# A change to a kernel

A Trainium2 kernel in raw Bass. Each change is traced through the code before it is run; then its result is given, and at the end why.

## The inputs

From the reference program:

~~~python
D_MODEL = 1024
BATCH = 1
SEQ = 512
DEPTH = 4
N_MIXERS = 3
EXPAND = 2
D_INNER = EXPAND * D_MODEL
POOL_WINDOWS = (2, 4, 8, 16)
N_POOL_GROUPS = len(POOL_WINDOWS)
POOL_GROUP = D_INNER // N_POOL_GROUPS
CONV_WIDTH = 3
N_HEADS = 16
QK_NOPE_DIM = 128
QK_ROPE_DIM = 64
V_HEAD_DIM = D_INNER // N_HEADS
Q_LORA_RANK = 384
KV_LORA_RANK = 256
MLA_IN_DIM = Q_LORA_RANK + KV_LORA_RANK + QK_ROPE_DIM + D_INNER
ATTN_SCALE = (QK_NOPE_DIM + QK_ROPE_DIM) ** -0.5
ROPE_BASE = 10000.0
Q_BLOCK = 128
NORM_EPS = 1e-6
MAX_POS_OFFSET = 1024
N_POOL = (DEPTH + 2) // 3
N_CONV = (DEPTH + 1) // 3
N_MLA = DEPTH // 3
DEPTH_2 = 1
HEAD_DIM = 64
SWA_HEADS = 4
SWA_KV_HEADS = 2
SWA_WINDOW = 128
SWA_BLOCK = 128
MOBA_HEADS = 4
MOBA_BLOCK = 256
MOBA_TOPK = 3
MOBA_QCHUNK = 64
DN_HEADS = 4
DN_HEAD_DIM = 128
DN_CONV = 4
DN_CHUNK = 64
D_FF = 2816
FFN_CONV = 3
NEG_INF = -1e30
SWA_Q = SWA_HEADS * HEAD_DIM
SWA_KV = SWA_KV_HEADS * HEAD_DIM
MOBA_W = MOBA_HEADS * HEAD_DIM
def setup_inputs(seed=0):
    out = dict(first_inputs(seed))
    for name, value in second_inputs(seed + 1).items():
        if name != "x":
            out[name + "_2"] = value
    return out
def setup_inputs(seed=0):
    import zlib
    import numpy as np
    out = dict(_drawn_inputs(seed))
    spreads = {}
    factors = {'mla_norm': 8.0,
     'mla_q_norm': 8.0,
     'mla_kv_norm': 8.0,
     'swa_sinks_2': 64.0,
     'ffn_conv_b_2': 3.436}
    for name, (base, spread) in spreads.items():
        noise = np.random.default_rng([zlib.crc32(name.encode()), seed]).standard_normal(out[name].shape)
        drawn = base * np.exp(spread * noise) if base else spread * noise
        out[name] = __import__('jax').numpy.asarray(drawn.astype(out[name].dtype))
    for name, factor in factors.items():
        out[name] = (out[name] * factor).astype(out[name].dtype)
    return out
~~~

## The kernel

This version passes the check below. Parts that the changes do not touch are left out, as marked.

~~~python
import concourse.bass as bass
import concourse.mybir as mybir
from contextlib import ExitStack
F32 = mybir.dt.float32
F32R = mybir.dt.float32r
I32 = mybir.dt.int32
ALU = mybir.AluOpType
ACT = mybir.ActivationFunctionType
AX = mybir.AxisListType
P = 128
S = 512
D = 1024
DI = 2048
DT = D // P
# ... lines 15 to 20 left out
SCALE = (128 + 64) ** -0.5
# ... lines 22 to 47 left out
for _name, _n in (("ident", P), ("swap", P), ("causal", P), ("poolfix", 4 * PAD), ("freq", 2), ("phase", 2),
                  ("eps", 1), ("eps2", 1)):
# ... lines 50 to 75 left out
class Count:
    def __init__(self, start=0):
        self.n, self.i, self.per = start, None, 0
    def up(self, by=1):
        self.n += by
        return self.now()
    def now(self, ahead=0):
        return self.n + ahead if self.i is None else self.i * self.per + (self.n + ahead)
    def enter(self, i, per):
        self.i, self.per, self.first = i, per, self.n
    def leave(self, times):
        assert self.n == self.first + self.per, (self.n, self.first, self.per)
        self.n, self.i = self.first + self.per * times, None
# ... lines 89 to 181 left out
def program(nc, x_in, stream, params_in, consts_in, consts2_in, pos_in, out, phases):
    ctx = ExitStack()
    with ctx:
        def sb(name, shape, dt=F32, on=ctx):
            return on.enter_context(nc.sbuf_tensor(name, shape, dt))
        def sem(name):
            return ctx.enter_context(nc.semaphore(name))
        params = sb("params_sb", [P, NPARAMS])
        consts = sb("consts_sb", [P, NCONSTS])
        ones = sb("ones", [P, P])
        small = sb("small", [P, 16])
        gain_both = sb("gain_both", [P, DT])
        warm = sb("warm", [P, 1])
# ... lines 195 to 218 left out
        rstd = sb("rstd", [P, S])
        std = sb("std", [P, S])
# ... lines 221 to 225 left out
        r_final = prod
# ... lines 227 to 267 left out
        og = sb("og", [P, 2, S], F32, over)
        over.close()
        over = ExitStack()
        mixed = sb("mixed", [P, DT, S], F32, over)
        consts2 = sb("consts2_sb", [P, NCONSTS2], F32, over)
        kb, decay = mixed[:, 0:4, :], mixed[:, 4:8, :]
        l_mat = kb.rearrange("p h (b k) -> p h b k", k=P)
        zc = sb("zc", [P, 4, S], F32, over)
        qf = sb("qf", [P, 4, S], F32, over)
        a_q = sb("a_q", [P, 2, S], F32, over)
        raw = sb("raw", [P, S], F32, over)
        kf = sb("kf", [P, 4, S], F32, over)
        vf = sb("vf", [P, 4, S], F32, over)
        cpad = sb("cpad", [P, 4 + S], F32, over)
        rows = sb("rows", [P, S], F32, over)
        a_kv = sb("a_kv", [P, 2, S], F32, over)
        b_q = sb("b_q", [P, 2, S], F32, over)
        b_k = sb("b_k", [P, 2, S], F32, over)
        b_v = sb("b_v", [P, 2, S], F32, over)
        xt = sb("xt", [P, 4, 4, P], F32, over)
        squares_over = ExitStack()
        squares8 = sb("squares8", [P, 8, S], F32, squares_over)
        squares_over.close()
        vbeta = sb("vbeta", [P, 4, 4, P], F32, over)
        kdec = sb("kdec", [P, 4, 4, P], F32, over)
        reset = sb("reset", [P, S], F32, over)
        state = sb("state", [P, 4, P], F32, over)
        vnew = sb("vnew", [P, S], F32, over)
        cy = sb("cy", [P, 2, S], F32, over)
        cols = sb("cols", [P, 4, 68], F32, over)
        rc = sb("rc", [P, 16], F32, over)
        ceg = sb("ceg", [P, 4, 4], F32, over)
        cbe = sb("cbe", [P, 4, 4], F32, over)
        ckd = sb("ckd", [P, 4, 4], F32, over)
        absy, rn = cy[:, 0, :], cy[:, 1, :]
        egl = sb("egl", [P, 4, 8], F32, over)
        soft = sb("soft", [P, 2, 3, 2], F32, over)
        nega = sb("nega", [P, 1], F32, over)
        over.close()
        proj = ctx.enter_context(nc.psum_tensor("proj", [P, BANKS, S], F32))
        aux = ctx.enter_context(nc.psum_tensor("aux", [P, 4, S], F32))
        loaded = [sem("loaded0"), sem("loaded1")]
        norm_loaded = sem("norm_loaded")
        consts_loaded = sem("consts_loaded")
        x_loaded = [sem(f"x_loaded{h}") for h in range(5)]
        stored = sem("stored")
        stage_free = sem("stage_free")
        hi_done = sem("hi_done")
        slot_free = sem("slot_free")
        taken = sem("taken")
        sq_done = sem("sq_done")
        xh_done = sem("xh_done")
        xl_done = sem("xl_done")
        ssum_done = sem("ssum_done")
# ... lines 322 to 327 stand in the diff
        silu_done = sem("silu_done")
        gate_done = sem("gate_done")
        x_done = sem("x_done")
        pos_loaded = sem("pos_loaded")
        angle_done = sem("angle_done")
        cs_done = sem("cs_done")
        norm_done = sem("norm_done")
        lat_done = sem("lat_done")
        mul_done = sem("mul_done")
        lath_done = sem("lath_done")
        extra_done = sem("extra_done")
        scores_done = sem("scores_done")
        bias_done = sem("bias_done")
        exp_done = sem("exp_done")
        probs_done = sem("probs_done")
        turned = sem("turned")
        pt_done = sem("pt_done")
        pv_done = sem("pv_done")
        og_done = sem("og_done")
        up_done = sem("up_done")
        up_taken = sem("up_taken")
        v_taken = sem("v_taken")
        sums_done = sem("sums_done")
        probs2_done = sem("probs2_done")
        k_rope_in = sem("k_rope_in")
        k_rot_done = sem("k_rot_done")
        ready = sem("ready")
        dve_step = sem("dve_step")
        consts2_loaded = sem("consts2_loaded")
        conv_done = sem("conv_done")
        heads_in = sem("heads_in")
        mix_pe, mix_dve, mix_act = sem("mix_pe"), sem("mix_dve"), sem("mix_act")
        PE_STEP, DVE_STEP, ACT_STEP = (Steps(names) for names in mixer_steps())
        def banks(i):
            return proj[:, i, :] if i < BANKS else aux[:, i - BANKS, :]
        def blocks_of(ap):
            return ap.rearrange("p (b k) -> p b k", k=P)
        def level(l):
            return consts2[:, l * P:l * P + P].unsqueeze(1).broadcast_to([P, 4, P])
        def head_bank(h, i):
            return (aux if i == 0 else proj)[:, h, :]
        def decay_of(h):
            return blocks_of(decay[:, h, :])
        def pair_of(k):
            tl, qb = k // 4, k % 4
            first = max(qb - 1, 0) if tl < 2 else 0
            return tl, qb, first * P, (qb + 1 - first) * P
        def pair_scores(k):
            tl, _, _, w = pair_of(k)
            if tl < 2:
                return aux[:, 2 * (k % 2), :].rearrange("p (t n) -> p t n", t=2)[:, :, 0:w]
            return aux[:, 2 * (k % 2):2 * (k % 2) + 2, 0:w]
        block = ctx.enter_context(nc.Block())
        def par(name, f):
            at = f + PARAMS[name]
            return params[:, bass.ds(at, 1)]
        def con(name, n=1, at=0):
            return consts[:, CONSTS[name] + at:CONSTS[name] + at + n]
# ... lines 386 to 405 left out
        def score_banks(qb, w):
            return aux[:, 2 * (qb % 2):2 * (qb % 2) + 2, 0:w]
# ... lines 408 to 410 left out
        MAXIMUM, BIAS, SUM, INVERSE = range(4)
# ... lines 412 to 440 left out
        def _(pool):
            pool.memset(ones[:, :], 1.0).then_inc(stage_free, RING)
# ... lines 443 to 475 left out
        def _(pe):
            unit, tile = Count(), Count()
            al = Count()
            squares = Count()
            def products(bank, blocks, rhs, first_wait=None, hold=False):
                if bank is None:
                    o = aux[:, 0, :]
# ... lines 483 to 543 left out
            def stats():
                if two_sums[0]:
                    pe.wait_ge(both_done, 1)
                    pe.matmul(aux[:, 1, :], ones[:, :], ssum_gain[:, :], start=True, stop=True).then_inc(stat_done, 1)
                    squares.up(DT)
                pe.wait_ge(ssum_done, squares.up(DT))
                pe.matmul(aux[:, 0, :], ones[:, :], ssum[:, :], start=True, stop=True).then_inc(stat_done, 1)
            def latent_attention():
# ... lines 552 to 556 left out
                pe.matmul(aux[:, 0, :], ones[:, :], ssum[:, :], start=True, stop=True).then_inc(stat_done, 1)
                pe.wait_ge(norm_done, 2)
                pe.matmul(aux[:, 1, :], ones[:, :], sum_kv[:, :], start=True, stop=True).then_inc(stat_done, 1)
# ... lines 560 to 563 left out
                pe.matmul(aux[:, 2, :], con("swap", P), q_sin[:, :], start=True, stop=True).then_inc(extra_done, 1)
# ... lines 565 to 568 left out
                def up(stationary_blocks, latent, at=0):
                    j = next(ups)
                    kind, ends, _ = UP_TILES[j]
                    if j < 2:
                        pe.wait_ge(taken, tile.now(1 + j))
                    up_free(pe, j)
                    pe.wait_ge(stage_free, unit.now(1 + RING))
                    o, slot = up_bank(j), unit.n % RING
                    for b in range(stationary_blocks):
                        cols, k = slice((at + b) * P, (at + b + 1) * P), latent + b
                        pe.matmul(o, w_hi[:, slot, cols], lat_h[:, k, :], start=(b == 0), stop=False)
                        pe.matmul(o, w_hi[:, slot, cols], lat_l[:, k, :], start=False, stop=False)
                        mm = pe.matmul(o, w_lo[:, slot, cols], lat_h[:, k, :], start=False, stop=(b == stationary_blocks - 1))
                    if ends is None:
                        mm.then_inc(up_done, 1)
                    else:
                        mm.then_inc(slot_free, 1)
                        unit.up()
# ... lines 587 to 590 left out
                def swap_up():
                    j = next(ups)
                    up_free(pe, j)
                    pe.matmul(up_bank(j), con("swap", P), q_sin[:, :], start=True, stop=True).then_inc(up_done, 1)
# ... lines 595 to 623 left out
                def turn(p, qb):
                    for h in (1, 0):
                        pe.wait_ge(probs2_done if h else probs_done, 4 * p + qb + 1)
                        for kb in range(qb + 1):
                            keys = slice(kb * P, kb * P + P)
                            mm = pe.transpose(score_banks(qb, S)[:, h, keys], pr[:, qb % 2, h, keys], con("ident", P))
# ... lines 630 to 720 left out
            def per_block(h, b, stationary, moving, turn=False):
                for blk in range(4):
                    o = blocks_of(head_bank(h, b))[:, blk, :]
                    if turn:
                        mm = pe.transpose(o, moving(blk), con("ident", P))
# ... lines 726 to 731 left out
            def delta_products():
                tiles(2)
                pe.wait_ge(heads_in, 20)
                for h in HEADS:
                    made(pe.matmul(head_bank(h, 0), ones[:, :], squares8[:, h, :], start=True, stop=True), ("ssk", h))
                tiles(1)
                for h in HEADS:
                    pe.wait_ge(mix_act, ACT_STEP["sk", h])
                    made(pe.matmul(head_bank(h, 0), ones[:, :], squares8[:, 4 + h, :], start=True, stop=True), ("ssq", h))
# ... lines 741 to 848 left out
            def turn(k):
                if 1 <= k <= PAIRS:
# ... lines 851 to 855 left out
                    for t in range(2):
                        for kb_ in range(w // P):
                            mm = pe.transpose(banks(2 + t)[:, kb_ * P:kb_ * P + P],
                                              probs[:, k % 2, t, kb_ * P:kb_ * P + P], con("ident", P))
# ... lines 860 to 876 left out
            def hybrid_mixer():
# ... lines 878 to 881 left out
                for blk in range(4):
                    if blk >= 2:
                        pe.wait_ge(mix_act, ACT_STEP["avc", blk - 2])
                    for i, v in enumerate((a_kv[:, 1, :], b_v[:, 0, :], b_v[:, 1, :])):
                        mm = pe.transpose(banks(4 * (blk % 2) + 1)[:, i * P:i * P + P], v[:, blk * P:blk * P + P], con("ident", P))
# ... lines 887 to 889 left out
                for c in range(CHUNKS):
# ... lines 891 to 895 left out
                    if c % 2:
                        pe.wait_ge(mix_act, max(ACT_STEP["osq", c // 2], ACT_STEP["mc", 2 * c - 2]))
                        for h in HEADS:
                            col = 3 * P + 4 * (c // 2) + h
                            mm = pe.matmul(banks(1)[:, col:col + 1], osq[:, c // 2 % 2, h, :], ones[:, 0:1],
                                           start=True, stop=True, skip_group_check=True)
                        made(mm, ("osum", c // 2))
                    values(2 * c + 1)
                for k in (PAIRS, PAIRS + 1):
                    attend(k)
                    turn(k)
                    values(k)
                pe.wait_ge(mix_dve, DVE_STEP["orc"])
                for blk in range(4):
                    mm = pe.transpose(banks(0)[0:4, blk * P:blk * P + P], rc[:, blk * 4:blk * 4 + 4], con("ident", P))
                made(mm, "ornt")
                pe.wait_ge(mix_dve, DVE_STEP["orn"])
                for h in HEADS:
                    made(pe.matmul(banks(4 + h), consts[0:4, CONSTS["ident"] + h:CONSTS["ident"] + h + 1]
                                   .broadcast_to([4, P]), rn[0:4, :], start=True, stop=True), ("ob", h))
            pe.wait_ge(stage_free, RING)
            if phases[0] == "final":
                stats()
            for n, ph in enumerate(phases):
                if ph.startswith("pool"):
                    project_in(IT)
                    with Rolled(pe, 4, {unit: 12, tile: 8}) as g:
                        for t in range(4):
                            products(tile.n % BANKS, 8, of_x)
                        for t in range(4):
                            products(tile.n % BANKS, 4, lambda c: (act_h[:, g * 4 + (4 + c), :], act_l[:, g * 4 + (4 + c), :]),
                                     (lambda c: pe.wait_ge(al_done, al.n + IT)) if t == 0 else None)
                    project_out(IT, 4, al.n + IT)
                    al.up(2 * IT)
                if ph == "conv":
                    project_in(4 * IT)
                    project_out(IT, 4, al.n)
                    al.up(IT)
                if ph == "mla":
                    latent_attention()
                    al.up(IT)
                if ph == "mixer":
                    hybrid_mixer()
                    two_sums[0] = False
                    project_out(DT, 2, al.n)
                    al.up(DT)
                    stats()
                if ph == "ffn":
                    project_in(2 * FT)
                    project_out(FT, 6, al.n)
                    al.up(FT)
                    stats()
                if split_after(n):
                    x_norms[0] += 1
                    side_by_side[0] = phases[n + 1] in GROUPED
                    two_sums[0] = two_norms(n)
        @block.scalar
        def _(act):
            unit, tile = Count(), Count()
            sqs, hs, stds, als, prods, silus, gates, xs = (Count() for _ in range(8))
            def his(n):
                for _ in range(n):
                    u = unit.n
                    pair = (u // 2) % 2
                    value = 16 * (u // RING + 1)
                    if unit.i is not None:
                        value = unit.i * (unit.per // RING * 16) + value
                    act.wait_ge(loaded[pair], value)
                    act.wait_ge(slot_free, unit.now(1))
                    act.activation(w_hi[:, u % RING, :], w_stage[:, u % RING, :], ACT.Copy).then_inc(hi_done, 1)
                    unit.up()
            def square(of, gain=1.0):
                if sqs.n > 1:
                    act.wait_ge(ssum_done, sqs.now() - 1)
                act.activation(sq[:, sqs.n % 2, :], of, ACT.Square, scale=gain).then_inc(sq_done, 1)
                sqs.up()
            def residual_tile(f, gain, twice=False):
                square(x[:, f, :])
                if twice:
                    square(x[:, f, :], par("final_norm", f))
                if gain:
                    operand_hi(f, gain, twice)
            def operand_hi(f, gain, twice=False):
                act.activation(xh[:, f, :], x[:, f, :], ACT.Identity,
                               scale=gain_both[:, bass.ds(f, 1)] if twice else par(gain, f)).then_inc(xh_done, 1)
                hs.up()
# ... lines 982 to 998 stand in the diff
                        his(per_tile)
                        act.wait_ge(taken, tile.up() + BANKS)
                        residual_tile(i * 4 + t, gain, twice)
                deviation(ahead, twice)
            def out_tiles_of_y(per_tile):
                with Rolled(act, DT // 4, {unit: 4 * per_tile, tile: 4, sqs: 4}):
                    for t in range(4):
                        his(per_tile)
                        act.wait_ge(slot_free, unit.now())
                        square(proj[:, tile.n % BANKS, :])
                        tile.up()
                deviation(False)
            def updated_tiles(gain, ahead):
                for f in range(DT):
                    act.wait_ge(x_done, xs.up())
                    residual_tile(f, gain)
                    if ahead and f >= DT - 4:
                        his(1)
                deviation(False)
            def operand(slot, wait, value):
                act.wait_ge(wait, value)
                act.activation(act_h[:, slot, :], prod[:, :], ACT.Copy).then_inc(ah_done, 1)
            def latent_attention():
                act.dma_start(pos_i[:, :], pos_in).then_inc(pos_loaded, 16)
                for t in range(5):
                    his(2)
                    act.wait_ge(taken, tile.up() + BANKS)
                    square(lat[:, t, :])
                his(2)
                tile.up()
                for bank, n, to in ((0, 384, std), (1, 256, std_kv)):
                    stds.up()
                    act.wait_ge(stat_done, stds.n)
                    act.activation(to[:, :], aux[:, bank, :], ACT.Sqrt, bias=con("eps"), scale=1.0 / n).then_inc(std_done, 1)
                his(2)
                for f in range(5):
                    if f in (1, 3):
                        his(2)
                    act.wait_ge(mul_done, f + 1)
                    gain_f = par("q_norm", f) if f < 3 else par("kv_norm", f - 3)
                    act.activation(lat_h[:, f, :], lat[:, f, :], ACT.Identity, scale=gain_f).then_inc(lath_done, 1)
                his(2)
                for t in range(IT):
                    if t >= 4:
                        his(2)
                    act.wait_ge(taken, tile.up() + BANKS)
                    act.activation(zs[:, t, :], zs[:, t, :], ACT.Silu).then_inc(silu_done, 1)
                    silus.up()
                    if t == 8:
                        for i, table in enumerate((cs, sn)):
                            act.wait_ge(angle_done, i + 1)
                            act.activation(table[:, :], angle[:, i, :], ACT.Sin).then_inc(cs_done, 1)
                assert unit.n == attention_unit + 4
# ... lines 1052 to 1056 left out
                def expo(p, qb):
# ... lines 1058 to 1061 left out
                    for h in range(2):
                        e = act.activation(pr[:, qb % 2, h, 0:w], score_banks(qb, w)[:, h, :], ACT.Exp,
                                           bias=stat(BIAS, qb)[:, h:h + 1], scale=SCALE, accum_out=stat(SUM, qb)[:, h:h + 1])
# ... lines 1065 to 1107 left out
            def hybrid_mixer():
                act.dma_start(consts2[:, :], consts2_in).then_inc(consts2_loaded, 16)
                ins = Count()
# ... lines 1111 to 1136 left out
                made(act.activation(raw[0:4, :], raw[0:4, :], ACT.Tanh, scale=0.5), "tanh")
                made(act.activation(absy[32:36, :], absy[32:36, :], ACT.Exp, scale=-1.0), "e1")
                made(act.activation(absy[32:36, :], absy[32:36, :], ACT.Ln, bias=ones[32:36, 0:1]), "ln")
                made(act.activation(nega[32:36, :], params[32:36, PARAMS["a_log"]:PARAMS["a_log"] + 1], ACT.Exp), "nega")
                his_of(1)
                for h in HEADS:
                    act.wait_ge(mix_pe, PE_STEP["ssk", h])
                    made(act.activation(squares8[:, h, :], head_bank(h, 0), ACT.Sqrt, bias=con("eps")), ("sk", h))
                his_of(1)
                for h in HEADS:
                    act.wait_ge(mix_pe, PE_STEP["ssq", h])
                    made(act.activation(squares8[:, 4 + h, :], head_bank(h, 0), ACT.Sqrt, bias=con("eps")), ("sq", h))
# ... lines 1149 to 1153 left out
                made(act.activation(ceg[:, :, :], cols[:, :, 32:36], ACT.Exp), "cexp")
                his_of(2)
                act.wait_ge(mix_dve, DVE_STEP["cd"])
                made(act.activation(ckd[:, :, :], ckd[:, :, :], ACT.Exp), "ckd")
                for h in HEADS:
                    act.wait_ge(mix_dve, DVE_STEP["dt", h])
                    made(act.activation(egl[:, h, :], head_bank(h, 0)[:, CHUNK - 1::CHUNK], ACT.Exp), ("egl", h))
                    made(act.activation(decay[:, h, :], decay[:, h, :], ACT.Exp), ("edt", h))
                his_of(1)
                for h in HEADS:
                    act.wait_ge(mix_pe, PE_STEP["vt", h])
                    for blk in range(4):
                        ins = act.activation(vbeta[:, h, blk, :], head_bank(h, 0)[:, blk * P:blk * P + P], ACT.Copy,
                                             scale=cols[:, blk, h:h + 1])
                    made(ins, ("vb", h))
                his_of(1)
                for h in HEADS:
                    act.wait_ge(mix_dve, DVE_STEP["kbe", h])
                    for blk in range(4):
                        ins = act.activation(kdec[:, h, blk, :], head_bank(h, 0)[:, blk * P:blk * P + P], ACT.Copy,
                                             scale=ckd[:, blk, h:h + 1])
# ... lines 1175 to 1179 left out
                for h in HEADS:
                    act.wait_ge(mix_pe, PE_STEP["bg2", h])
                    made(act.activation(eg[:, h, :, :], blocks_of(head_bank(h, 1)), ACT.Exp), ("eg", h))
# ... lines 1183 to 1186 left out
                for h in HEADS:
                    act.wait_ge(mix_pe, PE_STEP["wt", h])
                    made(act.activation(vf[:, h, :], head_bank(h, 0), ACT.Copy, scale=-1.0), ("nw", h))
# ... lines 1190 to 1192 left out
                def attend(k):
                    if k < PAIRS:
                        tl, qb, first, w = pair_of(k)
                        act.wait_ge(mix_dve, DVE_STEP["mx", k])
                        for t in range(2):
                            e = act.activation(probs[:, k % 2, t, 0:w], pair_scores(k)[:, t, :], ACT.Exp,
                                               bias=soft[:, k % 2, 0, t:t + 1], accum_out=soft[:, k % 2, 1, t:t + 1])
                        if tl < 2:
                            e = act.activation(soft[:, k % 2, 2, :], soft[:, k % 2, 2, :], ACT.Exp)
# ... lines 1202 to 1235 left out
                made(act.activation(rc[:, :], banks(1)[:, 3 * P:3 * P + 16], ACT.Sqrt, bias=con("eps"), scale=1.0 / P), "osqrt")
# ... lines 1237 to 1244 left out
            act.activation(warm[:, :], ones[:, 0:1], ACT.Square)
# ... lines 1246 to 1294 left out
                if ph == "mla":
                    latent_attention()
                    out_tiles(4, nxt, ahead, twice)
                if ph == "mixer":
                    hybrid_mixer()
                    out_tiles_of_y(2)
                    if nxt:
                        updated_tiles(nxt, ahead)
                if ph == "ffn":
                    def gated(f, units=4):
                        his(units)
                        tile.up(2)
                        act.wait_ge(gate_done, gates.up())
                        act.activation(yg[:, 0, :], yg[:, 0, :], ACT.Gelu_apprx_tanh).then_inc(silu_done, 1)
                        silus.up()
                        operand(f, prod_done, prods.up())
                    gated(0, 2)
                    gated(1, 2)
                    with Rolled(act, FT // 2 - 1, {unit: 8, tile: 4, gates: 2, silus: 2, prods: 2}) as i:
                        for t in range(2):
                            gated(i * 2 + (2 + t))
                    out_tiles_of_y(6)
        @block.vector
        def _(dve):
            unit, tile, step = Count(), Count(), Count()
            sqs, hs, stds, prods, als, silus, gates, xs = (Count() for _ in range(8))
            def link(ins):
                ins.then_inc(dve_step, 1)
                dve.wait_ge(dve_step, step.up())
            def bank(n_units):
                unit.up(n_units)
                dve.wait_ge(slot_free, unit.now() + RING)
                return proj[:, tile.n % BANKS, :]
            def take(ins):
                ins.then_inc(taken, 1)
                dve.wait_ge(taken, tile.up() + BANKS)
            def add_square(total=ssum):
                dve.wait_ge(sq_done, sqs.up())
                dve.tensor_tensor(total[:, :], total[:, :], sq[:, (sqs.n - 1) % 2, :], ALU.add).then_inc(ssum_done, 1)
                dve.wait_ge(ssum_done, sqs.now())
            def residual_tile(f, gain, twice=False):
                add_square()
                if twice:
                    add_square(ssum_gain)
                if gain:
                    operand_lo(f, gain, twice)
            def operand_lo(f, gain, twice=False):
                dve.wait_ge(xh_done, hs.up())
                dve.scalar_tensor_tensor(xl[:, f, :], x[:, f, :], gain_both[:, bass.ds(f, 1)] if twice else par(gain, f),
                                         xh[:, f, :].bitcast(F32), ALU.mult, ALU.subtract).then_inc(xl_done, 1)
            def deviation(twice=False):
                if twice:
                    dve.scalar_tensor_tensor(ssum_gain[:, :], ssum[:, :], EPS, ssum_gain[:, :],
# ... lines 1348 to 1354 stand in the diff
                    return
                stds.up()
# ... lines 1357 to 1363 stand in the diff
                    link(dve.tensor_tensor(gain_both[:, :], params[:, PARAMS["final_norm"]:PARAMS["final_norm"] + DT],
                                           params[:, PARAMS[gain]:PARAMS[gain] + DT], ALU.mult))
                with Rolled(dve, DT // 4, {unit: 4 * per_tile, tile: 4, sqs: 8 if twice else 4, hs: 4 if gain else 0}) as i:
                    for t in range(4):
                        f = i * 4 + t
                        take(dve.tensor_tensor(x[:, f, :], bank(per_tile), x[:, f, :], ALU.add))
                        residual_tile(f, gain, twice)
                deviation(twice)
            def out_tiles_of_y(per_tile, post):
                with Rolled(dve, DT // 4, {unit: 4 * per_tile, tile: 4, sqs: 4}) as i:
                    for t in range(4):
                        b = bank(per_tile)
                        add_square()
                        take(dve.tensor_scalar(y[:, i * 4 + t, :], b, par(post, i * 4 + t), None, ALU.mult))
                deviation()
            def add_normed(gain):
                for f in range(DT):
                    link(dve.tensor_tensor(y[:, f, :], y[:, f, :], rstd[:, :], ALU.mult))
                    dve.tensor_tensor(x[:, f, :], x[:, f, :], y[:, f, :], ALU.add).then_inc(x_done, 1)
                    dve.wait_ge(x_done, xs.up())
                    if gain and f:
                        residual_tile(f - 1, gain)
                if gain:
                    residual_tile(DT - 1, gain)
                if gain:
                    deviation()
            def rest(slot):
                als.up()
                dve.wait_ge(ah_done, als.now())
                dve.tensor_tensor(act_l[:, slot, :], prod[:, :], act_h[:, slot, :].bitcast(F32),
                                  ALU.subtract).then_inc(al_done, 1)
                dve.wait_ge(al_done, als.now())
            def angles(i):
                freq, phase = con("freq", 1, i), con("phase", 1, i)
                if i == 0:
                    dve.wait_ge(pos_loaded, 16)
                link(dve.tensor_copy(turns[:, :], pos_i[:, :]))
                link(dve.tensor_scalar(angle[:, i, :], turns[:, :], freq, None, ALU.mult))
                link(dve.tensor_scalar(turns_i[:, :], angle[:, i, :], phase, 1.0 / TWO_PI, ALU.add, ALU.mult))
                link(dve.tensor_copy(turns[:, :], turns_i[:, :]))
                for part in TWO_PI_PARTS:
                    link(dve.scalar_tensor_tensor(angle[:, i, :], turns[:, :], -part, angle[:, i, :], ALU.mult, ALU.add))
                link(dve.tensor_scalar(angle[:, i, :], angle[:, i, :], phase, 3.1415925, ALU.add, ALU.min))
                dve.tensor_scalar(angle[:, i, :], angle[:, i, :], -3.1415925, None, ALU.max).then_inc(angle_done, 1)
                dve.wait_ge(angle_done, i + 1)
            def latent_attention():
                for t in range(5):
                    take(dve.tensor_tensor(lat[:, t, :], bank(2), rstd[:, :], ALU.mult))
                    dve.wait_ge(sq_done, sqs.up())
                    total = ssum if t < 3 else sum_kv
                    if t == 3:
                        dve.tensor_copy(total[:, :], sq[:, (sqs.n - 1) % 2, :]).then_inc(ssum_done, 1)
                    else:
# ... lines 1417 to 1421 left out
                take(dve.tensor_tensor(tk[:, :], bank(2), rstd[:, :], ALU.mult))
                for part, fs in enumerate((range(3), range(3, 5))):
                    stds.up()
                    dve.wait_ge(std_done, stds.n)
                    link(dve.reciprocal(rlat[:, :], (std_kv if part else std)[:, :]))
# ... lines 1427 to 1435 left out
                for t in range(IT):
                    take(dve.tensor_tensor(zs[:, t, :], bank(2), rstd[:, :], ALU.mult))
# ... lines 1438 to 1444 left out
                    if t == 13:
                        dve.wait_ge(extra_done, 1)
                        dve.tensor_tensor(k_rot[:, :], k_rot[:, :], aux[:, 2, :], ALU.add).then_inc(k_rot_done, 1)
                        dve.wait_ge(k_rot_done, 1)
                assert unit.n == attention_unit
                ups, taken_ups = iter([j for j, (kind, _, _) in enumerate(UP_TILES) if kind != "v"]), Count()
# ... lines 1451 to 1467 left out
                def row_max(p, qb):
# ... lines 1469 to 1471 left out
                    link(dve.tensor_tensor(diagonal, diagonal, con("causal", P).unsqueeze(1).broadcast_to([P, 2, P]), ALU.add))
                    link(dve.tensor_reduce(stat(MAXIMUM, qb), score_banks(qb, w), AX.X, ALU.max))
                    dve.tensor_scalar(stat(BIAS, qb), stat(MAXIMUM, qb), -SCALE, None, ALU.mult).then_inc(bias_done, 1)
                def normalise(p, qb):
# ... lines 1476 to 1479 left out
                    dve.reciprocal(stat(INVERSE, qb), stat(SUM, qb)).then_inc(sums_done, 1)
# ... lines 1481 to 1531 left out
            def hybrid_mixer():
# ... lines 1533 to 1536 left out
                def conv_tile(n, f):
                    take(dve.tensor_tensor(cpad[:, 3:3 + S], bank(2), rstd[:, :], ALU.mult))
# ... lines 1539 to 1550 left out
                take(dve.tensor_tensor(raw[:, :], bank(2), rstd[:, :], ALU.mult))
# ... lines 1552 to 1559 left out
                def take_tile():
                    to, i, scale = next(rest_tiles)
                    take(dve.scalar_tensor_tensor(to[:, i, :], bank(2), scale, rstd[:, :], ALU.mult, ALU.mult))
                def normed(to, h, lengths, name, step):
                    dve.wait_ge(mix_act, ACT_STEP[step, h])
                    link(dve.reciprocal(lengths, lengths))
# ... lines 1566 to 1625 left out
                for h in HEADS:
# ... lines 1627 to 1629 left out
                    made(dve.scalar_tensor_tensor(xt[:, h, :, :], xt[:, h, :, :], -1.0,
                                                  con("ident", P).unsqueeze(1).broadcast_to([P, 4, P]),
# ... lines 1632 to 1639 left out
                for h in HEADS:
                    made(dve.tensor_tensor(e_mat[:, h, :, :], l_mat[:, h, :, :], level(1), ALU.mult), ("e1", h))
                for h in HEADS:
                    dve.wait_ge(mix_act, ACT_STEP["eg", h])
                    made(dve.tensor_tensor(blocks_of(qf[:, h, :]), blocks_of(qf[:, h, :]), eg[:, h, :, :], ALU.mult), ("qd", h))
                for l in range(1, LEVELS):
                    if l < LEVELS - 1:
                        for h in HEADS:
                            dve.wait_ge(mix_pe, PE_STEP[f"y{l}", h])
                            made(dve.tensor_tensor(e_mat[:, h, :, :], l_mat[:, h, :, :], level(l + 1), ALU.mult), (f"e{l + 1}", h))
                    for h in HEADS:
                        dve.wait_ge(mix_pe, PE_STEP[f"p{l}", h])
                        if l < LEVELS - 1:
                            link(dve.tensor_tensor(x_mat[:, h, :, :], x_mat[:, h, :, :], blocks_of(head_bank(h, 1)),
                                                   ALU.subtract))
                        made(dve.tensor_tensor(xt[:, h, :, :], xt[:, h, :, :], blocks_of(head_bank(h, 0)),
                                               ALU.subtract), (f"xt{l}", h))
                for i, slope in enumerate(SLOPES_SWA + SLOPES_MOBA):
                    ins = dve.tensor_scalar(slope_ident[:, i, :], con("ident", P), -slope, None, ALU.mult)
                made(ins, "slopes")
                def attend(k):
                    if 1 <= k <= PAIRS:
                        n = k - 1
                        tl, qb, first, w = pair_of(n)
                        sums = soft[:, n % 2, 1, :]
                        dve.wait_ge(mix_act, ACT_STEP["ex", n])
                        if tl < 2:
                            link(dve.tensor_tensor(sums, sums, soft[:, n % 2, 2, :], ALU.add))
                        link(dve.reciprocal(sums, sums))
                        for t in range(2):
                            ins = dve.tensor_scalar(probs[:, n % 2, t, 0:w], probs[:, n % 2, t, 0:w], sums[:, t:t + 1], None, ALU.mult)
                        made(ins, ("nr", n))
                    if k < PAIRS:
                        tl, qb, first, w = pair_of(k)
                        nmax, rest_of = soft[:, k % 2, 0, :], soft[:, k % 2, 2, :]
                        dve.wait_ge(mix_pe, PE_STEP["s", k])
                        link(dve.tensor_reduce(nmax, pair_scores(k), AX.X, ALU.max))
                        if tl < 2:
                            sinks = params[:, PARAMS["sinks"] + 2 * tl:PARAMS["sinks"] + 2 * tl + 2]
                            link(dve.tensor_tensor(nmax, nmax, sinks, ALU.max))
                            link(dve.tensor_scalar(nmax, nmax, -1.0, None, ALU.mult))
                            made(dve.tensor_tensor(rest_of, nmax, sinks, ALU.add), ("mx", k))
                        else:
                            made(dve.tensor_scalar(nmax, nmax, -1.0, None, ALU.mult), ("mx", k))
                for c in range(CHUNKS):
                    attend(2 * c)
                    if c < CHUNKS - 1:
                        dve.wait_ge(mix_pe, PE_STEP["su", c])
                        for h in HEADS:
                            if c:
                                ins = dve.scalar_tensor_tensor(state[:, h, :], state[:, h, :], egl[:, h, c:c + 1],
                                                               banks(0)[:, h * P:h * P + P], ALU.mult, ALU.add)
                            else:
                                ins = dve.tensor_copy(state[:, h, :], banks(0)[:, h * P:h * P + P])
# ... lines 1694 to 1700 stand in the diff
                for k in (PAIRS, PAIRS + 1):
                    attend(k)
                dve.wait_ge(mix_act, ACT_STEP["osqrt"])
                made(dve.reciprocal(rc[:, :], rc[:, :]), "orc")
                def lo_of_mixed(k):
                    als.up()
                    dve.wait_ge(ah_done, als.now())
                    dve.tensor_tensor(act_l[:, k, :], mixed[:, k, :], act_h[:, k, :].bitcast(F32),
                                      ALU.subtract).then_inc(al_done, 1)
                for k in range(2):
                    lo_of_mixed(k)
                dve.wait_ge(mix_pe, PE_STEP["ornt"])
                made(dve.tensor_copy(rn[0:4, :], banks(0)[0:4, :]), "orn")
                for k in range(2, 4):
                    lo_of_mixed(k)
                for h in HEADS:
                    dve.wait_ge(mix_pe, PE_STEP["ob", h])
                    link(dve.scalar_tensor_tensor(mixed[:, 4 + h, :], mixed[:, 4 + h, :], par("dn_norm", 0), banks(4 + h),
                                                  ALU.mult, ALU.mult))
                    made(dve.tensor_tensor(mixed[:, 4 + h, :], mixed[:, 4 + h, :], zc[:, h, :], ALU.mult), ("on", h))
                    if h:
                        lo_of_mixed(3 + h)
                lo_of_mixed(7)
            dve.memset(ssum[:, :], 0.0).then_inc(taken, BANKS)
            dve.memset(std[:, :], 0.0).then_inc(slot_free, RING)
            dve.wait_ge(taken, BANKS)
            dve.wait_ge(slot_free, RING)
            dve.memset(rstd[:, :], 0.0).then_inc(ready, 1)
            dve.wait_ge(ready, 1)
            for f in range(DT):
                operand_lo(f, NORM_OF[phases[0]])
            for f in range(DT):
                add_square()
            deviation()
            for n, ph in enumerate(phases):
                nxt = NORM_OF[phases[n + 1]] if split_after(n) else None
                twice = split_after(n) and two_norms(n)
                if ph in GROUPED:
                    dve.wait_ge(slot_free, unit.now() + RING + TOGETHER * 2)
                if ph.startswith("pool"):
                    link(dve.memset(upad[:, :, 0:PAD], 0.0))
                    for g, w in enumerate(WINDOWS):
                        for t in range(4):
                            u = upad[:, t % 2, :]
                            take(dve.tensor_tensor(u[:, PAD:PAD + S], bank(2), rstd[:, :], ALU.mult))
                            link(dve.tensor_tensor_scan(wsum[:, :], u[:, PAD:PAD + S], u[:, PAD - w:PAD - w + S],
                                                        0.0, ALU.add, ALU.subtract))
                            link(dve.tensor_tensor(wsum[:, 0:PAD], wsum[:, 0:PAD], con("poolfix", PAD, PAD * g),
                                                   ALU.mult))
                            dve.scalar_tensor_tensor(prod[:, :], wsum[:, :], 1.0 / w, u[:, PAD:PAD + S],
                                                     ALU.mult, ALU.subtract).then_inc(prod_done, 1)
                            dve.wait_ge(prod_done, prods.up())
                            rest(4 + 4 * g + t)
                    with Rolled(dve, 4, {unit: 12, tile: 8, silus: 4, als: 4}) as g:
                        for t in range(4):
                            take(dve.tensor_tensor(z4[:, t, :], bank(2), rstd[:, :], ALU.mult))
# ... lines 1757 to 1763 left out
                if ph == "conv":
                    link(dve.memset(qpad[:, 0:2], 0.0))
                    with Rolled(dve, IT, {unit: 8, tile: 4, silus: 1, als: 1, prods: 1, step: 5}) as f:
                        take(dve.tensor_tensor(cb[:, :], bank(2), rstd[:, :], ALU.mult))
                        take(dve.tensor_tensor(hb[:, :], bank(2), rstd[:, :], ALU.mult))
# ... lines 1769 to 1773 left out
                        take(dve.tensor_tensor(hb[:, :], bank(2), rstd[:, :], ALU.mult))
                        link(dve.tensor_tensor(yb[:, :], yb[:, :], hb[:, :], ALU.mult))
                        take(dve.tensor_tensor(zb[:, :], bank(2), rstd[:, :], ALU.mult))
# ... lines 1777 to 1788 left out
                if ph == "ffn":
                    link(dve.memset(gpad[:, :, 0:2], 0.0))
                    def conv3(t, f):
                        take(dve.tensor_tensor(gpad[:, t, 2:2 + S], bank(2), rstd[:, :], ALU.mult))
# ... lines 1793 to 1817 left out
def weight_blocks(a, phase):
# ... lines 1819 to 1873 left out
    if phase == "mixer":
# ... lines 1875 to 1879 left out
        ba = np.zeros((D, P), np.float32)
# ... lines 1881 to 1904 left out
def pack(a, phases):
# ... lines 1906 to 1938 left out
    consts[:, CONSTS["eps"]] = EPS
    consts[:, CONSTS["eps2"]] = EPS * EPS
# ... lines 1941 to 1955 left out
def kernel(**inputs):
# ... lines 1957 to 1967 left out
    return np.ascontiguousarray(r.results[0]["out"].transpose(2, 1, 0)).reshape(1, S, D)
~~~

## The check

Each version is built for the chip and then run in the instruction-level simulator with its race detector on. The run must end, and the outputs must be finite and agree with the reference within bounds. A version can fail by a data race, a semaphore race, a deadlock, NaN or inf, wrong values, a read of memory that it has not written, or a refusal by the build. The simulator fills memory that was never written with NaN and refuses most reads of bytes that still belong to an earlier tile.

## Change 1, to the kernel above

~~~diff
--- before.py
+++ after.py
@@ -322,6 +322,7 @@
         stat_done = sem("stat_done")
         both_done = sem("both_done")
         std_done = sem("std_done")
+        log_done = sem("log_done")
         prod_done = sem("prod_done")
         ah_done = sem("ah_done")
         al_done = sem("al_done")
@@ -982,17 +983,24 @@
             def deviation(ahead, twice=False):
                 if ahead:
                     his(4)
+                act.activation(warm[:, :], ones[:, 0:1], ACT.Ln)
                 if twice:
                     stds.up()
                     act.wait_ge(stat_done, stds.n)
-                    act.activation(std[:, :], aux[:, 1, :], ACT.Sqrt, bias=con("eps2"), scale=1.0 / D).then_inc(std_done, 1)
+                    act.activation(std[:, :], aux[:, 1, :], ACT.Ln, bias=con("eps2"), scale=1.0 / D).then_inc(log_done, 1)
+                    act.wait_ge(log_done, stds.n)
+                    act.activation(rstd[:, :], std[:, :], ACT.Exp, scale=-0.5).then_inc(std_done, 1)
                     stds.up()
                     act.wait_ge(stat_done, stds.n)
-                    act.activation(r_final[:, :], aux[:, 0, :], ACT.Sqrt, bias=con("eps"), scale=1.0 / D).then_inc(std_done, 1)
+                    act.activation(r_final[:, :], aux[:, 0, :], ACT.Ln, bias=con("eps"), scale=1.0 / D).then_inc(log_done, 1)
+                    act.wait_ge(log_done, stds.n)
+                    act.activation(r_final[:, :], r_final[:, :], ACT.Exp, scale=-0.5).then_inc(std_done, 1)
                     return
                 stds.up()
                 act.wait_ge(stat_done, stds.n)
-                act.activation(std[:, :], aux[:, 0, :], ACT.Sqrt, bias=con("eps"), scale=1.0 / D).then_inc(std_done, 1)
+                act.activation(std[:, :], aux[:, 0, :], ACT.Ln, bias=con("eps"), scale=1.0 / D).then_inc(log_done, 1)
+                act.wait_ge(log_done, stds.n)
+                act.activation(rstd[:, :], std[:, :], ACT.Exp, scale=-0.5).then_inc(std_done, 1)
             def out_tiles(per_tile, gain, ahead, twice):
                 with Rolled(act, DT // 4, {unit: 4 * per_tile, tile: 4, sqs: 8 if twice else 4, hs: 4 if gain else 0}) as i:
                     for t in range(4):
@@ -1348,7 +1356,6 @@
                                              ALU.mult, ALU.add).then_inc(both_done, 1)
                     stds.up()
                     dve.wait_ge(std_done, stds.n)
-                    link(dve.reciprocal(rstd[:, :], std[:, :]))
                     stds.up()
                     dve.wait_ge(stat_done, stds.n)
                     link(dve.memset(ssum[:, :], 0.0))
@@ -1357,7 +1364,6 @@
                 dve.wait_ge(stat_done, stds.n)
                 link(dve.memset(ssum[:, :], 0.0))
                 dve.wait_ge(std_done, stds.n)
-                link(dve.reciprocal(rstd[:, :], std[:, :]))
             def out_tiles(per_tile, gain, twice):
                 if twice:
                     link(dve.memset(ssum_gain[:, :], 0.0))
@@ -1694,7 +1700,6 @@
                         made(ins, ("st", c))
                     if c == 0:
                         dve.wait_ge(std_done, stds.n)
-                        link(dve.reciprocal(r_final[:, :], r_final[:, :]))
                     link(dve.scalar_tensor_tensor(x[:, c, :], x[:, c, :], par("final_norm", c), r_final[:, :],
                                                   ALU.mult, ALU.mult))
                     attend(2 * c + 1)
~~~

### Trace

1. The diff, in order.
 - Semaphores: adds `log_done`.
 - Scalar `deviation`: adds an Ln into `warm` from `ones[:, 0:1]`.
 - `twice` part one: Sqrt of `aux[:, 1, :]` into `std` becomes Ln into `std` (inc `log_done`), a wait on `log_done`, and Exp with scale -0.5 into `rstd` (inc `std_done`).
 - `twice` part two: the same for `aux[:, 0, :]`, in place in `r_final`.
 - Plain branch: the same for `aux[:, 0, :]`, through `std` into `rstd`.
 - Vector `deviation`: two `link(dve.reciprocal(rstd...))` removed.
 - Vector mixer: `link(dve.reciprocal(r_final...))` at `c == 0` removed.

2. The `warm` line. `act.activation(warm[:, :], ones[:, 0:1], ACT.Ln)` has SBUF operands that both exist; Ln(1) = 0. `ones` comes from `pool.memset(ones[:, :], 1.0).then_inc(stage_free, RING)`. Does the Scalar queue hold until that memset ends? An earlier printed line, `act.activation(warm[:, :], ones[:, 0:1], ACT.Square)`, reads the same column. The lines between it and the phases are left out, so its direct guard is not shown. By the first `deviation`, the Scalar engine has passed `ssum_done` waits, and no printed line ties those to the Pool memset. Its result has no printed reader. The Trainium skill's PSUM page gives ScalarE a strict FIFO queue, so the `sq_done` and `log_done` increments of later activations cover the `warm` writes, and Scalar waits on `ssum_done` or `log_done` before it writes `warm` again. This line alone supports no failure that can be shown.

3. Arithmetic. Ln gives L = ln(v/1024 + eps), and Exp with scale -0.5 gives (v/1024 + eps)^-0.5, which is what Sqrt followed by reciprocal gave. The arguments are positive: `con("eps2")` is EPS*EPS = 1e-12 and `con("eps")` is 1e-6, added to sums of squares. The `twice` input `ssum*EPS + ssum_gain` is non-negative too. So no NaN arises here. The [P,1] bias and the PSUM source are unchanged in form. An Exp over SBUF fp32 is an ordinary ScalarE operation.

4. Who now writes `rstd`? Before, Vector did; now Scalar does. Can Scalar overwrite it while Vector still reads the old value? Vector's reads sit in `take(...)`, which waits on `taken` for its own completion, or in `link(...)`. Before each later overwrite of `rstd`, an `add_square` follows them on that queue. Tensor waits `pe.wait_ge(ssum_done, squares.up(DT))` (for `aux[:, 1, :]` in the `twice` branch `pe.wait_ge(both_done, 1)`, whose increment follows Vector's last `add_square`) before the ones-matmul that increments `stat_done`, and Scalar waits `stat_done` before Ln and Exp. The chain reaches the overwrite. The first `dve.memset(rstd[:, :], 0.0)` is followed by `dve.wait_ge(ready, 1)` ahead of every `add_square`, so it is inside the chain as well. In the other direction, Vector reads `rstd` only after `dve.wait_ge(std_done, stds.n)`, and that increment now sits on the Exp. Both sides are ordered.

5. The intermediates. `std` is written by Ln and read by Exp on the same engine with `log_done` between them. The next write of `std` waits for `stat_done`, which depends on squares that Vector adds after its `std_done` wait, hence after that Exp. `r_final` is `prod`; its in-place Exp waits for its Ln. Vector's read at `c == 0` follows `dve.wait_ge(std_done, stds.n)`, so dropping the reciprocal there loses no wait on the Scalar result. The removed `link` waits were needed only for the removed instructions.

6. Semaphore arithmetic. The new wait is `act.wait_ge(log_done, stds.n)`, where `stds` is the Scalar queue's count of statistics. Does every `stds.up()` have a matching `log_done` increment? In `deviation` each one has: one `up`, one Ln with `log_done`. But `stds` has another user.

7. That user is Scalar's `latent_attention`:
 `for bank, n, to in ((0, 384, std), (1, 256, std_kv)):` `stds.up()`, `act.wait_ge(stat_done, stds.n)`, `act.activation(to[:, :], aux[:, bank, :], ACT.Sqrt, ...).then_inc(std_done, 1)`.
 It raises `stds.n` by 2 and increments `std_done` twice, and `log_done` not at all. `log_done` first appears in this diff, so no line left out of the listing can increment it; the printed additions inside `deviation` are all of them.

8. Running the counts. Let k be the number of statistics before the mla phase, all from `deviation`, so `stds.n` = k and `log_done` = k after they finish. With one opening statistic, a pool phase and a conv phase, k = 3.
 - First trip: `stds.n` = 1, Ln raises `log_done` to 1, the wait for 1 passes, `std_done` = 1.
 - Middle trip, after the first pool: `stds.n` = 2, `log_done` = 2, passes. After conv: 3 and 3.
 - mla: the two Sqrt instructions take `stds.n` to 4 and 5, and `std_done` to 5; `log_done` stays 3.
 - After mla, `out_tiles(4, nxt, ahead, twice)` always ends in `deviation(ahead, twice)`. It does `stds.up()`, giving 6; `stat_done` reaches 6 from Tensor's matmul; Ln raises `log_done` to 4; `act.wait_ge(log_done, 6)` finds 4.
 For any k the wait asks k + 3 and the value is k + 1.

9. Can anything later supply the missing two? Every `log_done` increment is on the Scalar queue, behind the blocked wait. Vector then sits at `dve.wait_ge(std_done, stds.n)` for 6 with 5 present, and Tensor soon lacks operands from both. Nothing can release the queue. If the branch taken were `twice`, the first wait there would fall short by the same 2.

10. Does the mla phase run? `N_MLA = DEPTH // 3` = 1 with DEPTH = 4, and `if ph == "mla": latent_attention()` is followed at once by `out_tiles`. The phase list itself is left out, but the model has exactly one latent attention layer and its statistics can go nowhere else.

11. Other places. One added semaphore holds no data and takes no SBUF. Could `log_done` be a semaphore race? Only Scalar increments it, and only Scalar waits on it, one increment per wait up to mla, so each passing wait is met by its own Ln.

12. Weighing. The `rstd` ownership move is ordered in both directions, and the values are sound. The count mismatch after mla holds on every schedule, and no fault was found that must come before it. The forecast is a hang: Scalar waits for ever on `log_done` in the first `deviation` after latent attention.

Verdict before the run: it deadlocks (chance of passing: 3 in 100).

### Result

The version deadlocked.

~~~text
DeadlockException: Deadlock detected!
simulate(): machine quiescent with 43 timeline(s) still parked — deadlock:
  core 0 I-11715: parked on SemWait { wait: SyncWait { sync_type: semaphore, id: 120, ant_name: Some("std_done"), wait_mode: sem_ge_imm, wait_value: Some(6), wait_reg: None }, receive_overhead_ns: 7 }
  core 0 I-13681: parked on SemWait { wait: SyncWait { sync_type: semaphore, id: 110, ant_name: Some("stage_free"), wait_mode: sem_ge_reg, wait_value: None, wait_reg: Some("SP_tmp_76") }, receive_overhead_ns: 0 }
  core 0 I-283: parked on SemWait { wait: SyncWait { sync_type: semaphore, id: 111, ant_name: Some("hi_done"), wait_mode: sem_ge_reg, wait_value: None, wait_reg: Some("Pool_tmp_280") }, receive_overhead_ns: 35 }
  core 0 I-3714: parked on SemWait { wait: SyncWait { sync_type: semaphore, id: 110, ant_name: Some("stage_free"), wait_mode: sem_ge_imm, wait_value: Some(403), wait_reg: None }, receive_overhead_ns: 29 }
[cut]
~~~

## Trying a fix

Step 8 found it: with k = 3, `log_done` holds 4 while Scalar asks 6. The printed wait for `std_done` 6 matches step 9's Vector wait; the message is cut and shows no `log_done` line. `log_done` needs its own count, at all three waits, including `twice`.

~~~diff
--- before.py
+++ after.py
@@ -955,4 +955,5 @@
             unit, tile = Count(), Count()
             sqs, hs, stds, als, prods, silus, gates, xs = (Count() for _ in range(8))
+            logs = Count()
             def his(n):
                 for _ in range(n):
@@ -989,10 +990,10 @@
                     act.wait_ge(stat_done, stds.n)
                     act.activation(std[:, :], aux[:, 1, :], ACT.Ln, bias=con("eps2"), scale=1.0 / D).then_inc(log_done, 1)
-                    act.wait_ge(log_done, stds.n)
+                    act.wait_ge(log_done, logs.up())
                     act.activation(rstd[:, :], std[:, :], ACT.Exp, scale=-0.5).then_inc(std_done, 1)
                     stds.up()
                     act.wait_ge(stat_done, stds.n)
                     act.activation(r_final[:, :], aux[:, 0, :], ACT.Ln, bias=con("eps"), scale=1.0 / D).then_inc(log_done, 1)
-                    act.wait_ge(log_done, stds.n)
+                    act.wait_ge(log_done, logs.up())
                     act.activation(r_final[:, :], r_final[:, :], ACT.Exp, scale=-0.5).then_inc(std_done, 1)
                     return
@@ -1000,5 +1001,5 @@
                 act.wait_ge(stat_done, stds.n)
                 act.activation(std[:, :], aux[:, 0, :], ACT.Ln, bias=con("eps"), scale=1.0 / D).then_inc(log_done, 1)
-                act.wait_ge(log_done, stds.n)
+                act.wait_ge(log_done, logs.up())
                 act.activation(rstd[:, :], std[:, :], ACT.Exp, scale=-0.5).then_inc(std_done, 1)
             def out_tiles(per_tile, gain, ahead, twice):
~~~

Each `logs.up()` now pairs with exactly one Ln that increments `log_done`, so latent attention no longer shifts the target; after it the wait asks 4 and finds 4. `stds` still counts `stat_done` and `std_done` as before. The remaining risk lies in what the hang hid: the `twice` branch, the mixer and ffn phases with `rstd` written by Scalar, and the final values. The printed waits order those accesses, so a pass is likely. Chance of passing: 88 in 100.

The patched version passed the check.

The run confirms that the separate count ends the hang and that the later phases, which the hang had hidden, pass in the simulator; the patched version was not run on a chip. The patch cures the fault. It adds no wait, removes none, and gives up no part of the change. The three changed waits and the new count ran together, so the run proves none of them alone.

## Why change 1 failed

The threshold of a wait must be one that the increments of that semaphore can reach without any that stand behind the blocked wait. Before the change Scalar's `deviation` had no wait on its own Sqrt, and every printed `stds.up()` on Scalar went with a `std_done` increment, in latent attention too. A chip would hang too, since nothing else raises `log_done`; the Trainium skill's page on debugging hangs lists unsatisfiable semaphore waits as a cause.

The trace in hindsight. The forecast was right, for the right cause. Steps 7 and 8 decided it, and both hold. Step 10 had left the phase list open; the run fits step 8's example. Step 2 rested on left-out lines for the `ones` read by `warm`; the patched version keeps that line and passed, which settles it for the simulator. The ordering of the moved `rstd` write in steps 4 and 5 is likewise kept by the patched version, which passed.

To carry over. When a new semaphore's wait borrows an existing counter, list every place that advances that counter and check that each is matched by an increment of the new semaphore before the next wait on it, including branches the change does not touch; otherwise give the new semaphore a count of its own.
